# A change to a kernel

A Trainium2 kernel in Tile. Each change is traced through the code before it is run; then its result is given, and at the end why.

## The inputs

From the reference program:

~~~python
D_MODEL = 1024
BATCH = 1
SEQ = 512
DEPTH = 2
HEAD_DIM = 64
BLOCK_Q = 128
ROPE_THETA = 10000.0
LN_EPS = 1e-5
N_SB_HEADS = D_MODEL // (2 * HEAD_DIM)
N_DSA_HEADS = D_MODEL // (2 * HEAD_DIM)
N_IDX_HEADS = 4
IDX_DIM = 64
DSA_TOPK_MAX = 256
N_DIFF_HEADS = D_MODEL // (2 * HEAD_DIM)
DIFF_DIM = HEAD_DIM
D_FF = ((-(-8 * D_MODEL // 3)) + 255) // 256 * 256
SB_W = N_SB_HEADS * HEAD_DIM
DSA_W = N_DSA_HEADS * HEAD_DIM
EVEN_SPLITS = (SB_W, SB_W, SB_W, DSA_W, HEAD_DIM, HEAD_DIM, N_IDX_HEADS * IDX_DIM, IDX_DIM, N_IDX_HEADS)
EVEN_IN = sum(EVEN_SPLITS)
EVEN_OUT = SB_W + DSA_W
DIFF_W = N_DIFF_HEADS * 2 * DIFF_DIM
N_EVEN = (DEPTH + 1) // 2
N_ODD = DEPTH // 2
ALPHA = (2 * DEPTH) ** 0.25
BETA = (8 * DEPTH) ** -0.25
kernel_name = 'hybrid_sb_dsa_diff_block'
F32 = jnp.float32
_drawn_inputs = setup_inputs
def setup_inputs(seed: int = 0) -> dict:
    key = jax.random.key(seed)
    ks = jax.random.split(key, 24)
    def nrm(i, shape, scale):
        return jax.random.normal(ks[i], shape, F32) * scale
    return {
        'x': nrm(0, (BATCH, SEQ, D_MODEL), 1.0),
        'c': nrm(1, (BATCH, D_MODEL), 1.0),
        'positions': jnp.broadcast_to(jnp.arange(SEQ, dtype=jnp.int32), (BATCH, SEQ)),
        'w_mod': nrm(2, (DEPTH, D_MODEL, 6 * D_MODEL), 0.1 * D_MODEL ** -0.5),
        'b_mod': nrm(3, (DEPTH, 6 * D_MODEL), 0.01),
        'w_in_even': nrm(4, (N_EVEN, D_MODEL, EVEN_IN), D_MODEL ** -0.5),
        'w_out_even': nrm(5, (N_EVEN, EVEN_OUT, D_MODEL), BETA * EVEN_OUT ** -0.5),
        'w_in_odd': nrm(6, (N_ODD, D_MODEL, 3 * DIFF_W), D_MODEL ** -0.5),
        'lam_q1': nrm(7, (N_ODD, DIFF_DIM), 0.1),
        'lam_k1': nrm(8, (N_ODD, DIFF_DIM), 0.1),
        'lam_q2': nrm(9, (N_ODD, DIFF_DIM), 0.1),
        'lam_k2': nrm(10, (N_ODD, DIFF_DIM), 0.1),
        'subln_g': 1.0 + nrm(11, (N_ODD, 2 * DIFF_DIM), 0.02),
        'w_out_odd': nrm(12, (N_ODD, DIFF_W, D_MODEL), BETA * DIFF_W ** -0.5),
        'ln_mix_g': 1.0 + nrm(13, (DEPTH, D_MODEL), 0.02),
        'ln_mix_b': nrm(14, (DEPTH, D_MODEL), 0.02),
        'w_gate': nrm(15, (DEPTH, D_MODEL, D_FF), D_MODEL ** -0.5),
        'w_up': nrm(16, (DEPTH, D_MODEL, D_FF), D_MODEL ** -0.5),
        'w_down': nrm(17, (DEPTH, D_FF, D_MODEL), BETA * D_FF ** -0.5),
        'ln_ffn_g': 1.0 + nrm(18, (DEPTH, D_MODEL), 0.02),
        'ln_ffn_b': nrm(19, (DEPTH, D_MODEL), 0.02),
    }
def setup_inputs(seed=0):
    import zlib
    import numpy as np
    out = dict(_drawn_inputs(seed))
    spreads = {}
    factors = {'b_mod': 3.051,
     'lam_q1': 33.536,
     'lam_k1': 52.408,
     'lam_q2': 26.441,
     'lam_k2': 41.327,
     'subln_g': 23.43}
    for name, (base, spread) in spreads.items():
        noise = np.random.default_rng([zlib.crc32(name.encode()), seed]).standard_normal(out[name].shape)
        drawn = base * np.exp(spread * noise) if base else spread * noise
        out[name] = jnp.asarray(drawn.astype(out[name].dtype))
    for name, factor in factors.items():
        out[name] = (out[name] * factor).astype(out[name].dtype)
    return out
~~~

## The kernel

This version passes the check below. Parts that the changes do not touch are left out, as marked.

~~~python
import math
from contextlib import ExitStack
import concourse.bass as bass
import concourse.tile as tile
from concourse import mybir
from concourse._compat import with_exitstack
F32 = mybir.dt.float32
F32R = mybir.dt.float32r
I32 = mybir.dt.int32
AF = mybir.ActivationFunctionType
OP = mybir.AluOpType
AX = mybir.AxisListType
PSUM = bass.MemoryType.PSUM
P = 128
S = 512
D = 1024
KT = D // P
FF = 2816
EPS = 1e-5
ALPHA = 4.0 ** 0.25
NEG = -1e30
TAKEN = -3e38
TAP = None
LAMBDA_INIT = 0.8 - 0.6 * math.exp(-0.3)
TURN_AT = 5
SEGS = [(0, 6), (6, 6), (12, 6), (18, 4)]
HALVES = [(0, 256), (256, 256)]
TWO_PI_A = 6.28125
TWO_PI_B = 0.0019350051879882812
TWO_PI_C = 3.019916050561733e-07
ROUND = 12582912.0
@with_exitstack
def hybrid_kernel(ctx, tc, x, c, positions, w_mod, b_mod, w_in_even, w_out_even, w_in_odd,
                  lam_q1, lam_k1, lam_q2, lam_k2, subln_g, w_out_odd, ln_mix_g, ln_mix_b,
                  w_gate, w_up, w_down, ln_ffn_g, ln_ffn_b, cst, out):
    nc = tc.nc
    pe, act, dve, pool, sp = nc.tensor, nc.scalar, nc.vector, nc.gpsimd, nc.sync
    cp = ctx.enter_context(tc.tile_pool(name="cp", bufs=1))
    sb = ctx.enter_context(tc.tile_pool(name="sb", bufs=1))
    ps = ctx.enter_context(tc.tile_pool(name="ps", bufs=1, space=PSUM))
    def T(tag, shape, dt, bufs, name=None):
        return sb.tile(shape, dt, tag=tag, name=name or tag, bufs=bufs)
    def acc(name="pp"):
        return ps.tile([P, S], F32, tag="pp", name=name, bufs=2)
    def bank(name="z"):
        return ps.tile([P, S], F32, tag="z", name=name, bufs=6)
    def wd(name, dt=F32):
        return T("wd", [P, S], dt, 5, name)
    def ab(name, dt=F32, n=1280):
        return T("ab", [P, 1280], dt, 5, name)[:, :n]
    def r1(name, dt=F32):
        return T("r1", [P, S], dt, 24, name)
    def raw(name="raw"):
        return T("raw", [P, 2048], F32, 2, name)
    ct = cp.tile([P, 2 * P + 2], F32, name="ct")
    sp.dma_start(ct, cst[:, :2 * P + 2])
    ident, swap = ct[:, 0:P], ct[:, P:2 * P]
    inv_col, sign_col = ct[:, 2 * P:2 * P + 1], ct[:, 2 * P + 1:2 * P + 2]
    vr2 = wd("vr2")
    act.dma_start(vr2[65:73, :P], c.rearrange("o (k p) -> (o k) p", p=P))
    for i, v in enumerate((ln_mix_g, ln_mix_b, ln_ffn_g, ln_ffn_b)):
        act.dma_start(vr2[16 * i:16 * i + 16, :P], v.rearrange("l (k p) -> (l k) p", p=P))
    act.dma_start(vr2[64:65, :P], subln_g)
    vr1 = wd("vr1")
    act.dma_start(vr1[:96, :P], b_mod.rearrange("l (k p) -> (l k) p", p=P))
    xa = [cp.tile([P, D], F32, name=f"xa{b}") for b in range(4)]
    for b in range(4):
        act.dma_start(xa[b], x[0, P * b:P * b + P, :])
    ct2 = wd("ct2")
    act.dma_start(ct2, cst[:, 2 * P + 2:6 * P + 2])
    pos_i = wd("pos_i", I32)
    act.dma_start(pos_i, bass.AP(tensor=positions.tensor, offset=positions.offset, ap=[[0, P], [1, S]]))
    lam_in = wd("lam_in")[:, :256].rearrange("p (a b) -> p a b", b=64)
    for i, v in enumerate((lam_q1, lam_k1, lam_q2, lam_k2)):
        act.dma_start(lam_in[:, i, :], bass.AP(tensor=v.tensor, offset=v.offset, ap=[[0, P], [1, 64]]))
    cst_r = cp.tile([P, 5, P], F32R, name="cst_r")
    ident_r, negtri_r, negones_r, bias_sb_r, bias_c_r = (cst_r[:, i, :] for i in range(5))
    bias_c = cp.tile([P, P], F32, name="bias_c")
    ones_m = cp.tile([P, P], F32, name="ones_m")
    dve.memset(ones_m, 1.0)
    mhalf = cp.tile([P, 32], F32, name="mhalf")
    dve.memset(mhalf, -0.5)
    cols1 = cp.tile([P, 96], F32, name="cols1")
    cols2 = cp.tile([P, 96], F32, name="cols2")
    pv = bank("pv")
    pe.transpose(pv[:, :73], vr2[:73, :P], ident[:73, :73])
    dve.tensor_copy(cols2[:, :73], pv[:, :73])
    sc_bc = cp.tile([P, KT, 32], F32, name="sc_bc")
    silu_c = cp.tile([P, KT], F32, name="silu_c")
    act.activation(silu_c, cols2[:, 65:73], AF.Silu)
    dve.tensor_copy(sc_bc, silu_c.unsqueeze(2).to_broadcast([P, KT, 32]))
    pv = bank("pv")
    pe.transpose(pv[:, :96], vr1[:96, :P], ident[:96, :96])
    dve.tensor_copy(cols1, pv[:, :96])
    dve.tensor_copy(ident_r, ident)
    dve.tensor_copy(cst_r[:, 1:5, :].rearrange("p a b -> p (a b)"), ct2)
    dve.tensor_copy(bias_c, ct2[:, 3 * P:4 * P])
    modc = cp.tile([P, 2, 48], F32, name="modc")
    def mod_cols(pm, n, dst, bias):
        s = wd("mods")[:, :n]
        dve.transpose(s, pm)
        dve.tensor_add(dst, s.rearrange("p (m e) -> p m e", e=32)[:, :, 0], bias)
    def quads(t):
        return t.rearrange("k (m q p) -> k q m p", q=4, p=32)
    def mod_start():
        pm = acc("pm")
        for k in range(KT):
            for i in range(2):
                t = ab("wm", n=D)
                sp.dma_start(t, w_mod[0, P * k:P * k + P, D * i:D * i + D])
                for q in range(4):
                    pe.matmul(pm[32 * q:32 * q + 32, 256 * i:256 * i + 256].rearrange("a (m p) -> a m p", p=32), lhsT=sc_bc[:, k, :],
                              rhs=quads(t)[:, q], start=(k == 0 and i == 0), stop=(k == KT - 1), skip_group_check=True)
        mod_cols(pm, S, modc[:, 0, 0:16], cols1[:, 0:16])
    def row_of(v, name):
        t = T("row", [P, D], F32, 2, name)
        sp.dma_start(t, bass.AP(tensor=v.tensor, offset=v.offset, ap=[[0, P], [1, D]]))
        return t
    rows = {}
    def mod_side(l, i):
        if i in (2, 5):
            rows[l, i] = row_of(b_mod[l, D * i:D * i + D], "grow")
        for h in range(2):
            c0 = D * i + S * h
            a = T("wm", [P, S], F32, 3, "macc")
            for k in range(KT):
                t = T("wm", [P, S], F32, 3, "wm")
                sp.dma_start(t, w_mod[l, P * k:P * k + P, c0:c0 + S])
                if k == 0:
                    dve.tensor_scalar(a, t, silu_c[:, 0:1], None, op0=OP.mult)
                else:
                    dve.scalar_tensor_tensor(a, t, silu_c[:, k:k + 1], a, op0=OP.mult, op1=OP.add)
                yield
            pm = acc("pm")
            if i in (2, 5):
                r = rows[l, i][:, S * h:S * h + S]
                pe.matmul(pm, lhsT=ones_m, rhs=a, start=True, stop=True)
                dve.scalar_tensor_tensor(r, pm, 1.0, r, op0=OP.add, op1=OP.add)
            else:
                for q in range(4):
                    pe.matmul(pm[32 * q:32 * q + 32, :P].rearrange("a (m p) -> a m p", p=32), lhsT=ones_m[:, :32], rhs=quads(a)[:, q],
                              start=True, stop=True, skip_group_check=True)
                j = 8 * i + 4 * h
                mod_cols(pm[:, :P], P, modc[:, l, j:j + 4], cols1[:, 48 * l + j:48 * l + j + 4])
    der = cp.tile([P, 18, KT], F32, name="der")
    def mcol(l, i):
        return modc[:, l, 8 * i:8 * i + 8]
    def plus1(j, col):
        dve.tensor_scalar(der[:, j, :], col, 1.0, None, op0=OP.add)
        return der[:, j, :]
    def drain(*gens):
        for g in gens:
            for _ in g:
                pass
    made, filling = set(), [None]
    def need(*tiles):
        while not all(id(t) in made for t in tiles):
            next(filling[0])
    def weave(main, fill, ratio):
        owed = 0.0
        filling[0] = fill
        for cost in main:
            owed += cost * ratio
            while owed > 0:
                got = next(fill, None)
                if got is None:
                    break
                owed -= got
    def chain(*gens):
        for g in gens:
            yield from g
    def beside(main, side, every):
        for i, cost in enumerate(main):
            if i % every == every - 1:
                next(side, None)
            yield cost
    def split_w(src, eng=None):
        n = src.shape[1] * src.shape[2]
        oh, ol = (T(t, [P, 1024], F32R, 4)[:, :n].rearrange("p (k m) -> p k m", m=src.shape[2]) for t in ("wh", "wl"))
        act.activation(oh, src, AF.Copy)
        (eng or dve).tensor_tensor(ol, src, oh, op=OP.subtract)
        return oh, ol
    def mm3(o, a, b, start, stop):
        (ah, al), (bh, bl) = a, b
        pe.matmul(o, lhsT=ah, rhs=bh, start=start, stop=False, skip_group_check=True)
        pe.matmul(o, lhsT=ah, rhs=bl, start=False, stop=False, skip_group_check=True)
        pe.matmul(o, lhsT=al, rhs=bh, start=False, stop=stop, skip_group_check=True)
    hh, hl = [None] * KT, [None] * KT
    def new_h():
        for m in range(KT):
            hh[m] = T("hh", [P, S], F32R, KT)
            hl[m] = T("hl", [P, S], F32R, KT)
    def hk(k, cs):
        return hh[k][:, cs], hl[k][:, cs]
    ALL = slice(0, S)
    def load_cols(w, c0, n):
        t = raw()[:, :KT * n].rearrange("p (k m) -> p k m", m=n)
        sp.dma_start(t, w[:, c0:c0 + n].rearrange("(k p) m -> p k m", p=P))
        return t
    def col_tiles(w, c0, uses):
        for i in range(0, len(uses), 2):
            t = load_cols(w, c0 + P * i, 2 * P)
            for j in range(2):
                yield t[:, :, P * j:P * j + P], uses[i + j]
    def dense(tiles):
        later = None
        for src, use in tiles:
            n = src.shape[-1]
            wh, wl = split_w(src)
            o = acc("po")
            for k in range(KT):
                mm3(o[:n], (wh[:, k, :], wl[:, k, :]), hk(k, ALL), k == 0, k == KT - 1)
                if k == 2 and later:
                    later()
                    later = None
                yield 0.65
            later = use(o)
        if later:
            later()
            yield 0.0
    turn_b = [None]
    def turn_last():
        if turn_b[0]:
            turn_b[0]()
            turn_b[0] = None
    def dense_first(tiles, halves):
        group = [(split_w(src), use, (acc if i < 2 else bank)("pf"), src.shape[-1]) for i, (src, use) in enumerate(tiles)]
        for c0, cn in halves:
            cs = slice(c0, c0 + cn)
            for k in range(KT):
                if k == TURN_AT:
                    turn_last()
                for (wh, wl), use, o, n in group:
                    mm3(o[:n, cs], (wh[:, k, :], wl[:, k, :]), hk(k, cs), k == 0, k == KT - 1)
                yield 0.65 * len(group) * cn / S
        for _, use, o, n in group:
            later = use(o)
            if later:
                later()
    def proj_tokens(w, c0, evac, parts=((0, 1, 2, 3),)):
        ws = []
        for kk in range(0, KT, 4):
            t = raw().rearrange("p (k m) -> p k m", m=S)
            sp.dma_start(t, w[P * kk:P * kk + 4 * P, c0:c0 + S].rearrange("(k p) m -> p k m", p=P))
            for k2 in range(0, 4, 2):
                wh, wl = split_w(t[:, k2:k2 + 2, :])
                ws += [(wh[:, j, :], wl[:, j, :]) for j in range(2)]
        for part in parts:
            os = [bank("pv") for _ in part]
            for k in range(KT):
                if k == TURN_AT:
                    turn_last()
                for b, o in zip(part, os):
                    bs = slice(P * b, P * b + P)
                    mm3(o, hk(k, bs), ws[k], k == 0, k == KT - 1)
                yield 0.65 * len(part)
            for b, o in zip(part, os):
                evac(b, o)
    cos_t = cp.tile([P, S], F32, name="cos_t")
    sin_t = cp.tile([P, S], F32, name="sin_t")
    def rope_tables():
        ang = wd("ang")
        dve.tensor_copy(ang, pos_i)
        dve.tensor_scalar(ang, ang, inv_col, None, op0=OP.mult)
        for t, turn, add in ((sin_t, 0.0, 0.0), (cos_t, 0.25, math.pi / 2)):
            n, r = wd("n"), wd("r")
            dve.tensor_scalar(n, ang, 1.0 / (2 * math.pi), turn, op0=OP.mult, op1=OP.add)
            dve.tensor_scalar(n, n, ROUND, None, op0=OP.add)
# ... lines 269 to 271 left out
            dve.scalar_tensor_tensor(r, n, -TWO_PI_C, r, op0=OP.mult, op1=OP.add)
            dve.tensor_scalar(r, r, add, None, op0=OP.add)
            dve.tensor_scalar(r, r, 3.1415925, -3.1415925, op0=OP.min, op1=OP.max)
            act.activation(t, r, AF.Sin)
        dve.tensor_scalar(sin_t, sin_t, sign_col, None, op0=OP.mult)
    def rope(dst, scale):
        def use(o):
            q = wd("rq")
            act.activation(q, o, AF.Copy, scale=scale)
            def later():
                rot = acc("rot")
                pe.matmul(rot, lhsT=swap, rhs=q, start=True, stop=True)
                t = wd("rt")
                dve.tensor_tensor(t, rot, sin_t, op=OP.mult)
                pool.tensor_tensor(q, q, cos_t, op=OP.mult)
                dve.tensor_tensor(dst, q, t, op=OP.add)
                made.add(id(dst))
            return later
        return use
    def keep(dst, scale=1.0):
        def use(o):
            act.activation(dst, o, AF.Copy, scale=scale)
            made.add(id(dst))
        return use
# ... lines 296 to 303 left out
    def ln_cols(i, g, b, sc, sh):
        G, B = der[:, 2 * i, :], der[:, 2 * i + 1, :]
        dve.scalar_tensor_tensor(G, sc, 1.0, g, op0=OP.add, op1=OP.mult)
        dve.scalar_tensor_tensor(B, sc, 1.0, b, op0=OP.add, op1=OP.mult)
        dve.tensor_tensor(B, B, sh, op=OP.add)
# ... lines 309 to 321 left out
        dve.tensor_scalar(xa[b], xa[b], r, nm, op0=OP.mult, op1=OP.add)
    def turn(bs, cols, g, bb):
        G, B = cols
        n = P * len(bs)
        cs = slice(P * bs[0], P * bs[0] + n)
        if bs[0] == 0:
            new_h()
        per = S // n
        for m0 in range(0, KT, per):
            t = bank("tx")
            for m in range(m0, m0 + per):
                for j, b in enumerate(bs):
                    pe.transpose(t[:, n * (m - m0) + P * j:n * (m - m0) + P * j + P], xa[b][:, P * m:P * m + P], ident)
            for m in range(m0, m0 + per):
                tm = t[:, n * (m - m0):n * (m - m0) + n]
                act.activation(hh[m][:, cs], tm, AF.Identity, scale=G[:, m:m + 1], bias=B[:, m:m + 1])
                h = wd("hf")[:, :n]
                dve.tensor_scalar(h, tm, G[:, m:m + 1], B[:, m:m + 1], op0=OP.mult, op1=OP.add)
                (pool if m % 2 else dve).tensor_tensor(hl[m][:, cs], h, hh[m][:, cs], op=OP.subtract)
        for b in bs:
            if b == 0:
                rows["g"], rows["b"] = row_of(g, "lng"), row_of(bb, "lnb")
            pool.tensor_tensor(xa[b], xa[b], rows["g"], op=OP.mult)
            pool.tensor_tensor(xa[b], xa[b], rows["b"], op=OP.add)
    def norm_to_h(cols, g, b):
        def after(blk, stage):
            if stage == 0:
                ln_block(blk)
            elif blk == 2:
                turn((0, 1), cols, g, b)
            elif blk == 3:
                turn_b[0] = lambda: turn((2, 3), cols, g, b)
        return after
    def rows_w(w, k0, nk, h):
        t = raw()[:, :nk * S].rearrange("p (k m) -> p k m", m=S)
        sp.dma_start(t, w[P * k0:P * k0 + P * nk, S * h:S * h + S].rearrange("(k p) m -> p k m", p=P))
        return t
    def down(w, k0, ops, grow, first):
        nk = len(ops)
        for h in range(2):
            os = [bank("pd") for _ in range(4)]
            for kk in range(0, nk, 2):
                if kk % 4 == 0:
                    t = rows_w(w, k0 + kk, min(4, nk - kk), h)
                wh, wl = split_w(t[:, kk % 4:kk % 4 + 2, :])
                for j in range(2):
                    for b in range(4):
                        bs = slice(P * b, P * b + P)
                        oh, ol = ops[kk + j]
                        mm3(os[b], (oh[:, bs], ol[:, bs]), (wh[:, j, :], wl[:, j, :]), kk + j == 0, kk + j == nk - 1)
                        yield 0.65
            for b in range(4):
                partial(os[b], b, h, grow, first)
    def down_last(w, k0, ops, grow, after):
        assert len(ops) == 4
        ws = {}
# ... lines 378 to 393 left out
    def ffn(l, grow, after):
        pend = None
        for si, (f0, nf) in enumerate(SEGS):
# ... lines 397 to 405 left out
            def gate_use(g):
                def use(o):
                    act.activation(g, o, AF.Silu)
                return use
            for f2 in range(f0, f0 + nf, 2):
                tg = load_cols(w_gate[l], P * f2, 256)
                tu = load_cols(w_up[l], P * f2, 256)
                tiles = []
                for j in range(2):
                    js = slice(P * j, P * j + P)
                    g = wd("sg")
                    tiles += [(tg[:, :, js], gate_use(g)), (tu[:, :, js], up_use(g))]
                if si == 0 and f2 == 0:
                    yield from dense_first(tiles, HALVES)
                else:
                    yield from dense(tiles)
            if pend:
                yield from down(w_down[l], *pend, grow(), si == 1)
            pend = (f0, ops)
        yield from down_last(w_down[l], *pend, grow(), after)
    mod_start()
    xt = [r1("xt") for _ in range(KT)]
    for m in range(KT):
        px = bank("px")
        for b in range(4):
            pe.transpose(px[:, P * b:P * b + P], xa[b][:, P * m:P * m + P], ident)
        (dve.tensor_copy if m % 2 else act.copy)(xt[m], px)
    new_h()
    scp = plus1(12, mcol(0, 1))
    for m in range(KT):
        s1, s2 = scp[:, m:m + 1], mcol(0, 0)[:, m:m + 1]
        act.activation(hh[m], xt[m], AF.Identity, scale=s1, bias=s2)
        dve.tensor_scalar(xt[m], xt[m], s1, s2, op0=OP.mult, op1=OP.add)
        (pool if m % 2 else dve).tensor_tensor(hl[m], xt[m], hh[m], op=OP.subtract)
    rope_tables()
    W = w_in_even[0]
    if TAP:
        TAP(nc,'modc0',modc[:,0,:16]); TAP(nc,'cos',cos_t); TAP(nc,'sin',sin_t)
        for m in range(KT): TAP(nc,f'h0_{m}',hh[m]); TAP(nc,f'l0_{m}',hl[m])
    kix, qix = r1("kix"), [r1("qix") for _ in range(2)]
    vd = cp.tile([P, 4, 68], F32, name="vd")
    vw = wd("vw")
    tk = raw()[:, :KT * P].rearrange("p (k m) -> p k m", m=P)
    for j in range(2):
        sp.dma_start(tk[:, :, 64 * j:64 * j + 64], W[:, 2432:2496].rearrange("(k p) m -> p k m", p=P))
    tq = load_cols(W, 2176, 256)
    tv = raw()[:, :KT * 68].rearrange("p (k m) -> p k m", m=68)
    sp.dma_start(tv[:, :, :64], W[:, 2112:2176].rearrange("(k p) m -> p k m", p=P))
    sp.dma_start(tv[:, :, 64:68], W[:, 2496:2500].rearrange("(k p) m -> p k m", p=P))
    def use_vw(o):
        act.activation(vw[:68, :], o[:68, :], AF.Copy)
    drain(dense_first([(tk, rope(kix, 1.0)), (tq[:, :, 0:P], rope(qix[0], 0.125)), (tq[:, :, P:256], rope(qix[1], 0.125)),
                       (tv, use_vw)], ((0, S),)))
    pv = bank("pv")
    for b in range(4):
        pe.transpose(pv[:, 68 * b:68 * b + 68], vw[:68, P * b:P * b + P], ident[:68, :68])
    dve.tensor_copy(vd.rearrange("p b m -> p (b m)"), pv[:, :272])
    wix = cp.tile([P, 4, 4], F32, name="wix")
    dve.tensor_scalar(wix, vd[:, :, 64:68], 0.5, None, op0=OP.mult)
    if TAP: TAP(nc,'kix',kix); TAP(nc,'qix0',qix[0]); TAP(nc,'vd',vd); TAP(nc,'wix',wix)
    maskb = {0: bias_c_r}
    scores = {}
    def index_scores():
        for i in range(3, 0, -1):
            n = P * (i + 1)
            sc = r1("score")[:, :n]
            scores[i] = sc
            dve.memset(sc[:, :P * i], 0.0)
# ... lines 474 to 497 left out
    oT = [None] * 8
    def put_o(hp, o):
        a, b = r1("o_h", F32R), r1("o_l", F32R)
        act.activation(a, o, AF.Copy)
        dve.tensor_tensor(b, o, a, op=OP.subtract)
        oT[hp] = (a, b)
    STRIP = ((0, 0, 0, 512), (1, 0, 512, 384), (2, 0, 1024, 256), (1, 384, 896, 128))
    SPAN = ((0, 0, 512), (1, 512, 1024), (2, 1024, 1280))
    def sb_heads(qk):
        Z, WT = {}, {}
        def scores_of(h):
            q, k = qk[h // 2]
            need(q, k)
            pb = 64 * (h % 2)
            z = Z[h] = [bank("za"), bank("zb"), bank("zc")]
            for s, (i, f, _, n) in enumerate(STRIP):
                pe.matmul(z[i][:, f:f + n], lhsT=k[pb:pb + 64, P * s:P * s + P], rhs=q[pb:pb + 64, P * s:S],
                          start=(f == 0), stop=False, skip_group_check=True)
                pe.matmul(z[i][:, f:f + P], lhsT=ident_r, rhs=bias_sb_r, start=False, stop=True, skip_group_check=True)
            l, hi, lo = ab("l"), ab("hi", F32R), ab("lo", F32R)
            for i, a, b in SPAN:
                zi, e = z[i][:, :b - a], slice(a, b)
                act.activation(l[:, e], zi, AF.Abs)
                act.activation(l[:, e], l[:, e], AF.Exp, scale=-1.0)
                act.activation(l[:, e], l[:, e], AF.Ln, bias=1.0)
                dve.scalar_tensor_tensor(l[:, e], zi, 0.0, l[:, e], op0=OP.max, op1=OP.add)
                dve.tensor_copy(hi[:, e], l[:, e])
                pool.tensor_tensor(lo[:, e], l[:, e], hi[:, e], op=OP.subtract)
            WT[h] = hi, lo
            return 2.3
        def suffix(h):
            z, (hi, lo) = Z[h], WT[h]
            for s in (0, 1, 3, 2):
                i, f, _, n = STRIP[s]
                for s2 in range(s, 4):
                    _, _, c2, n2 = STRIP[s2]
                    for op in (hi, lo):
                        pe.matmul(z[i][:, f + n - n2:f + n], lhsT=negtri_r if s2 == s else negones_r,
                                  rhs=op[:, c2:c2 + n2], start=False, stop=True, skip_group_check=True)
            w = ab("w")
            for i, a, b in SPAN:
                act.activation(w[:, a:b], z[i][:, :b - a], AF.Exp)
            WT[h] = w
            return 2.1
        def mix(hp):
            o = Z[2 * hp + 1][0]
            for j in range(2):
                h = 2 * hp + j
                for s, (_, _, c0, n) in enumerate(STRIP):
                    pe.matmul(o[64 * j:64 * j + 64, S - n:S], lhsT=v_sb[s][:, 64 * h:64 * h + 64], rhs=WT[h][:, c0:c0 + n],
                              start=(s == 0), stop=(s == 3), skip_group_check=True)
            put_o(hp, o)
            return 4.2
        yield scores_of(0)
        yield scores_of(1)
        for hp in range(4):
            yield suffix(2 * hp)
            if hp < 3:
                yield scores_of(2 * hp + 2)
            yield suffix(2 * hp + 1)
            yield mix(hp)
            if hp < 3:
                yield scores_of(2 * hp + 3)
    def softmax_rows(i, q, k, pb, e, ssum, mask):
        n = P * (i + 1)
        z = bank("zq")[:, :n]
        pe.matmul(z, lhsT=q[pb:pb + 64, P * i:P * i + P], rhs=k[pb:pb + 64, :n], start=True, stop=False, skip_group_check=True)
        pe.matmul(z[:, n - mask.shape[1]:], lhsT=ident_r, rhs=mask, start=False, stop=True, skip_group_check=True)
        nm = T("nm", [P, 1], F32, 8)
        dve.tensor_reduce(nm, z, axis=AX.X, op=OP.max, negate=True)
        act.activation(e, z, AF.Exp, bias=nm, accum_out=ssum)
    def transposed(e, i, eng):
# ... lines 570 to 578 left out
        return a
    def pipeline(units, stages):
        st = [{} for _ in units]
        last = max(lag for _, lag in stages)
        for t in range(len(units) + last):
            for f, lag in stages:
                u = t - lag
                if 0 <= u < len(units):
                    yield f(units[u], st[u])
    def dsa_heads(qd, kd):
        O = {}
        def one(u, st):
            h, i = u
            e = st["e"] = ab("e", n=P * (i + 1))
            ss = T("ss", [P, 2], F32, 8)
            softmax_rows(i, qd[h // 2], kd, 64 * (h % 2), e, ss[:, 0:1], maskb[i])
            dve.reciprocal(ss[:, 1:2], ss[:, 0:1])
            dve.tensor_scalar(e, e, ss[:, 1:2], None, op0=OP.mult)
            return 0.27 * (i + 1)
        def two(u, st):
            h, i = u
            st["t"] = transposed(st["e"], i, act if i > 1 else dve)
            return 0.11 * (i + 1)
        def three(u, st):
            h, i = u
            pb = 64 * (h % 2)
            if (h // 2) not in O:
                O[h // 2] = bank("o_dsa")
            o = O[h // 2]
            for s in range(i + 1):
                pe.matmul(o[pb:pb + 64, P * i:P * i + P], lhsT=vd[:, s, :64], rhs=st["t"][:, P * s:P * s + P],
                          start=(s == 0), stop=(s == i), skip_group_check=True)
            if h % 2 and i == 3:
                put_o(4 + h // 2, o)
            return 0.22 * (i + 1)
        yield from pipeline([(h, i) for h in range(8) for i in range(4)], ((one, 0), (two, 1), (three, 2)))
    qk_sb = [(r1("q_sb"), r1("k_sb")) for _ in range(4)]
    kd, qd = None, []
    def even_rest():
        nonlocal kd
        for hp in range(1, 4):
            if hp % 2 == 0:
                t[0] = load_cols(W, 128 * hp, 256), load_cols(W, 512 + 128 * hp, 256)
            js = slice(P * (hp % 2), P * (hp % 2) + P)
            yield from dense([(t[0][0][:, :, js], keep(qk_sb[hp][0], 0.125)), (t[0][1][:, :, js], keep(qk_sb[hp][1]))])
        tk = raw()[:, :KT * P].rearrange("p (k m) -> p k m", m=P)
        for j in range(2):
            sp.dma_start(tk[:, :, 64 * j:64 * j + 64], W[:, 2048:2112].rearrange("(k p) m -> p k m", p=P))
        kd = r1("kd")
        for hp in range(4):
            qd.append(r1("q_dsa"))
        yield from dense(chain([(tk, rope(kd, 1.0))], col_tiles(W, 1536, [rope(q, 0.125) for q in qd])))
    drain(index_scores())
    topk = top_keys()
    drain(beside(proj_tokens(W, 1024, evac_v), topk, 1))
    t = [(load_cols(W, 0, 256), load_cols(W, 512, 256))]
    drain(beside(dense([(t[0][0][:, :, 0:P], keep(qk_sb[0][0], 0.125)), (t[0][1][:, :, 0:P], keep(qk_sb[0][1]))]), topk, 2))
    rest = beside(even_rest(), topk, 2)
    mods0 = chain(mod_side(0, 2), mod_side(0, 3), mod_side(0, 4))
    weave(beside(sb_heads(qk_sb), mods0, 1), beside(rest, mods0, 3), 1.2)
    drain(rest)
    for _ in topk:
        pass
    if TAP:
        for m in range(1,4): TAP(nc,f'maskb{m}',maskb[m])
    drain(mods0)
    rest = down(w_out_even[0], 0, oT[:4], rows[0, 2], True)
    weave(dsa_heads(qd, kd), rest, 0.6)
    drain(rest)
    if TAP:
        for m in range(KT): TAP(nc,f'o0_{m}',oT[m][0])
    cols = ln_cols(0, cols2[:, 0:8], cols2[:, 16:24], mcol(0, 4), mcol(0, 3))
    drain(down_last(w_out_even[0], 4, oT[4:], rows[0, 2], norm_to_h(cols, ln_mix_g[0], ln_mix_b[0])))
    cols1c = []
    def mods_ffn0():
        yield from mod_side(0, 5)
        yield from mod_side(1, 0)
        yield from mod_side(1, 1)
        yield from mod_side(1, 3)
        yield from mod_side(1, 4)
    mods = mods_ffn0()
    def after_ffn0(blk, stage):
        if not cols1c:
            drain(mods)
            cols1c.append(norm_to_h(ln_cols(1, cols2[:, 32:40], cols2[:, 48:56], mcol(1, 1), mcol(1, 0)), ln_ffn_g[0], ln_ffn_b[0]))
        cols1c[0](blk, stage)
    drain(beside(ffn(0, lambda: rows[0, 5], after_ffn0), mods, 4))
    W = w_in_odd[0]
    lam = cp.tile([P, 8], F32, name="lam")
    for i in range(2):
        pr = wd("lam_p")[:, :64]
        dve.tensor_tensor(pr, lam_in[:, 2 * i, :], lam_in[:, 2 * i + 1, :], op=OP.mult)
        dve.tensor_reduce(lam[:, i:i + 1], pr, axis=AX.X, op=OP.add)
        act.activation(lam[:, 2 + i:3 + i], lam[:, i:i + 1], AF.Exp)
    dve.tensor_tensor(lam[:, 4:5], lam[:, 2:3], lam[:, 3:4], op=OP.subtract)
    dve.tensor_scalar(lam[:, 5:6], lam[:, 4:5], LAMBDA_INIT, None, op0=OP.add)
    lam_c = lam[:, 5:6]
    sub_g = cp.tile([P, 1], F32, name="sub_g")
    dve.tensor_scalar(sub_g, cols2[:, 64:65], 1.0 - LAMBDA_INIT, None, op0=OP.mult)
    v_od = {}
    def evac_vo(h2):
        def evac(b, o):
            v_od[b, h2] = r1("v_od")
            act.activation(v_od[b, h2], o, AF.Copy)
        return evac
    drain(proj_tokens(W, 2048, evac_vo(0), ((0, 1), (2, 3))))
    drain(proj_tokens(W, 2048 + S, evac_vo(1)))
    def diff_heads(qk):
        O = {}
        def one(u, st):
            h, i = u
            q, k = qk[h]
            need(q, k)
            n = P * (i + 1)
            es = [ab("e", n=512)[:, :n] for _ in range(2)]
            ss, rr = T("ss", [P, 2], F32, 8), T("rr", [P, 2], F32, 8)
            for cc in range(2):
                softmax_rows(i, q, k, 64 * cc, es[cc], ss[:, cc:cc + 1], bias_c_r)
            dve.reciprocal(rr, ss)
            dve.tensor_tensor(rr[:, 1:2], rr[:, 1:2], lam_c, op=OP.mult)
            dve.tensor_scalar(es[1], es[1], rr[:, 1:2], None, op0=OP.mult)
            dve.scalar_tensor_tensor(es[0], es[0], rr[:, 0:1], es[1], op0=OP.mult, op1=OP.subtract)
            st["e"] = es[0]
            return 0.43 * (i + 1) + 0.1
        def two(u, st):
            h, i = u
            st["t"] = transposed(st["e"], i, act)
            return 0.11 * (i + 1)
        def three(u, st):
            h, i = u
            if h not in O:
                O[h] = bank("o_df")
            o = O[h]
            for s in range(i + 1):
                pe.matmul(o[:, P * i:P * i + P], lhsT=st["t"][:, P * s:P * s + P], rhs=v_od[s, h // 4][:, P * (h % 4):P * (h % 4) + P],
                          start=(s == 0), stop=(s == i), skip_group_check=True)
            if i == 3:
                oc = wd("oc")
                dve.tensor_scalar(oc, o, 2.0 ** 64, -2.0 ** 64, op0=OP.min, op1=OP.max)
                sq = wd("sq")
                act.activation(sq, oc, AF.Square, scale=1.0 / 16)
                r = T("st", [P, 4, 4], F32, 2)
                dve.tensor_reduce(r[:, 0, :], sq.rearrange("p (i e) -> p i e", e=P), axis=AX.X, op=OP.add)
                dve.tensor_scalar(r[:, 1, :], r[:, 0, :], 2.0 ** 120, None, op0=OP.is_lt)
                dve.tensor_scalar(r[:, 2, :], r[:, 0, :], 2.0 ** 121, 2.0, op0=OP.min, op1=OP.mult)
                dve.tensor_scalar(r[:, 2, :], r[:, 2, :], EPS, None, op0=OP.add)
                pool.tensor_tensor(r[:, 3, :], r[:, 2, :], mhalf[:, :4], op=OP.pow)
                dve.tensor_tensor(r[:, 3, :], r[:, 3, :], r[:, 1, :], op=OP.mult)
                on = st["on"] = wd("on")
                dve.tensor_tensor(on.rearrange("p (i e) -> p i e", e=P), o.rearrange("p (i e) -> p i e", e=P),
                                  r[:, 3, :].unsqueeze(2).to_broadcast([P, 4, P]), op=OP.mult)
            return 0.22 * (i + 1)
        def four(u, st):
            h, i = u
            if i < 3:
                return 0.0
            po = bank("po")
            for j in range(4):
                pe.transpose(po[:, P * j:P * j + P], st["on"][:, P * j:P * j + P], ident)
            of = wd("of")
            dve.tensor_scalar(of, po, sub_g, None, op0=OP.mult)
            a, b = r1("o_h", F32R), r1("o_l", F32R)
            act.activation(a, of, AF.Copy)
            pool.tensor_tensor(b, of, a, op=OP.subtract)
            oT[h] = (a, b)
            return 0.43
        yield from pipeline([(h, i) for h in range(8) for i in range(4)], ((one, 0), (two, 1), (three, 2), (four, 4)))
    qk_od = [(r1("q_od"), r1("k_od")) for _ in range(8)]
    def odd_rest(h0, h1):
        for h in range(h0, h1):
            if h % 2 == 0:
                t[0] = load_cols(W, P * h, 256), load_cols(W, D + P * h, 256)
            js = slice(P * (h % 2), P * (h % 2) + P)
            yield from dense([(t[0][0][:, :, js], rope(qk_od[h][0], 0.125)), (t[0][1][:, :, js], rope(qk_od[h][1], 1.0))])
    mods1 = mod_side(1, 2)
    oT = [None] * 8
    drain(odd_rest(0, 1))
    rest = beside(odd_rest(1, 8), mods1, 4)
    def odd_fill():
        yield from rest
        drain(mods1)
        yield from down(w_out_odd[0], 0, oT[:4], rows[1, 2], True)
    rest2 = odd_fill()
    weave(diff_heads(qk_od), rest2, 1.5)
    drain(rest2)
    if TAP:
        for m in range(KT): TAP(nc,f'o1_{m}',oT[m][0])
    cols = ln_cols(2, cols2[:, 8:16], cols2[:, 24:32], mcol(1, 4), mcol(1, 3))
    drain(down_last(w_out_odd[0], 4, oT[4:], rows[1, 2], norm_to_h(cols, ln_mix_g[1], ln_mix_b[1])))
    def finish(b, stage):
        if stage:
            return
        r, nm = ln_rows(b)
        if b == 0:
            rows["g"], rows["b"] = row_of(ln_ffn_g[1], "lng"), row_of(ln_ffn_b[1], "lnb")
        for h in range(2):
            cs = slice(S * h, S * h + S)
            e = pool if h else dve
            t = xa[b][:, cs]
            act.activation(t, t, AF.Identity, scale=r, bias=nm)
# ... lines 779 to 782 left out
_INS = ['x', 'c', 'positions', 'w_mod', 'b_mod', 'w_in_even', 'w_out_even', 'w_in_odd', 'lam_q1', 'lam_k1',
        'lam_q2', 'lam_k2', 'subln_g', 'w_out_odd', 'ln_mix_g', 'ln_mix_b', 'w_gate', 'w_up', 'w_down',
        'ln_ffn_g', 'ln_ffn_b']
def shape_constants():
# ... lines 787 to 798 left out
    a[:, 2 * P] = np.tile(inv, 4)
    a[:, 2 * P + 1] = np.where((i % 64) < 32, -1.0, 1.0)
    return a
def build(tc, args):
    hybrid_kernel(tc, *args)
def kernel(**inputs):
# ... lines 805 to 809 left out
    for name in _INS:
        a = _np.ascontiguousarray(inputs[name])
        arrays[f"in_{name}_dram"] = a
        args.append(nc.dram_tensor(f"in_{name}_dram", a.shape, mybir.dt.from_np(a.dtype), kind="ExternalInput").ap())
    a = shape_constants()
    arrays["in_cst_dram"] = a
    args.append(nc.dram_tensor("in_cst_dram", a.shape, F32, kind="ExternalInput").ap())
    args.append(nc.dram_tensor("out_0_dram", (1, S, D), F32, kind="ExternalOutput").ap())
# ... lines 818 to 822 left out
~~~

## The check

Each version is built for the chip and then run in the instruction-level simulator with its race detector on. The run must end, and the outputs must be finite and agree with the reference within bounds. A version can fail by a data race, a semaphore race, a deadlock, NaN or inf, wrong values, a read of memory that it has not written, or a refusal by the build. The simulator fills memory that was never written with NaN and refuses most reads of bytes that still belong to an earlier tile. Tile gives a tile its slot at its first write; tiles of one tag take their slots in the order in which the code first writes them, while other ready work may be reordered; a deadlock over slots is found when the kernel is built.

## Change 1, to the kernel above

~~~diff
--- before.py
+++ after.py
@@ -23,6 +23,9 @@
 TAP = None
 LAMBDA_INIT = 0.8 - 0.6 * math.exp(-0.3)
 TURN_AT = 5
+SB_FILL = 0.85
+DSA_FILL = 0.75
+DIFF_FILL = 1.5
 SEGS = [(0, 6), (6, 6), (12, 6), (18, 4)]
 HALVES = [(0, 256), (256, 256)]
 TWO_PI_A = 6.28125
@@ -53,26 +56,24 @@
     def raw(name="raw"):
         return T("raw", [P, 2048], F32, 2, name)
     ct = cp.tile([P, 2 * P + 2], F32, name="ct")
+    crow = cp.tile([KT, P], F32, name="crow")
+    sp.dma_start(crow, c.rearrange("o (k p) -> (o k) p", p=P))
     sp.dma_start(ct, cst[:, :2 * P + 2])
     ident, swap = ct[:, 0:P], ct[:, P:2 * P]
     inv_col, sign_col = ct[:, 2 * P:2 * P + 1], ct[:, 2 * P + 1:2 * P + 2]
-    vr2 = wd("vr2")
-    act.dma_start(vr2[65:73, :P], c.rearrange("o (k p) -> (o k) p", p=P))
-    for i, v in enumerate((ln_mix_g, ln_mix_b, ln_ffn_g, ln_ffn_b)):
-        act.dma_start(vr2[16 * i:16 * i + 16, :P], v.rearrange("l (k p) -> (l k) p", p=P))
-    act.dma_start(vr2[64:65, :P], subln_g)
-    vr1 = wd("vr1")
-    act.dma_start(vr1[:96, :P], b_mod.rearrange("l (k p) -> (l k) p", p=P))
     xa = [cp.tile([P, D], F32, name=f"xa{b}") for b in range(4)]
     for b in range(4):
-        act.dma_start(xa[b], x[0, P * b:P * b + P, :])
+        sp.dma_start(xa[b], x[0, P * b:P * b + P, :])
+    vr1 = wd("vr1")
+    pool.dma_start(vr1[:96, :P], b_mod.rearrange("l (k p) -> (l k) p", p=P))
+    vr2 = wd("vr2")
+    for i, v in enumerate((ln_mix_g, ln_mix_b, ln_ffn_g, ln_ffn_b)):
+        pool.dma_start(vr2[16 * i:16 * i + 16, :P], v.rearrange("l (k p) -> (l k) p", p=P))
+    pool.dma_start(vr2[64:65, :P], subln_g)
+    pos_i = wd("pos_i", I32)
+    pool.dma_start(pos_i, bass.AP(tensor=positions.tensor, offset=positions.offset, ap=[[0, P], [1, S]]))
     ct2 = wd("ct2")
-    act.dma_start(ct2, cst[:, 2 * P + 2:6 * P + 2])
-    pos_i = wd("pos_i", I32)
-    act.dma_start(pos_i, bass.AP(tensor=positions.tensor, offset=positions.offset, ap=[[0, P], [1, S]]))
-    lam_in = wd("lam_in")[:, :256].rearrange("p (a b) -> p a b", b=64)
-    for i, v in enumerate((lam_q1, lam_k1, lam_q2, lam_k2)):
-        act.dma_start(lam_in[:, i, :], bass.AP(tensor=v.tensor, offset=v.offset, ap=[[0, P], [1, 64]]))
+    pool.dma_start(ct2, cst[:, 2 * P + 2:6 * P + 2])
     cst_r = cp.tile([P, 5, P], F32R, name="cst_r")
     ident_r, negtri_r, negones_r, bias_sb_r, bias_c_r = (cst_r[:, i, :] for i in range(5))
     bias_c = cp.tile([P, P], F32, name="bias_c")
@@ -81,17 +82,19 @@
     mhalf = cp.tile([P, 32], F32, name="mhalf")
     dve.memset(mhalf, -0.5)
     cols1 = cp.tile([P, 96], F32, name="cols1")
-    cols2 = cp.tile([P, 96], F32, name="cols2")
-    pv = bank("pv")
-    pe.transpose(pv[:, :73], vr2[:73, :P], ident[:73, :73])
-    dve.tensor_copy(cols2[:, :73], pv[:, :73])
+    cols2 = cp.tile([P, 65], F32, name="cols2")
     sc_bc = cp.tile([P, KT, 32], F32, name="sc_bc")
     silu_c = cp.tile([P, KT], F32, name="silu_c")
-    act.activation(silu_c, cols2[:, 65:73], AF.Silu)
+    pv = bank("pv")
+    pe.transpose(pv[:, :KT], crow, ident[:KT, :KT])
+    act.activation(silu_c, pv[:, :KT], AF.Silu)
     dve.tensor_copy(sc_bc, silu_c.unsqueeze(2).to_broadcast([P, KT, 32]))
     pv = bank("pv")
     pe.transpose(pv[:, :96], vr1[:96, :P], ident[:96, :96])
     dve.tensor_copy(cols1, pv[:, :96])
+    pv = bank("pv")
+    pe.transpose(pv[:, :65], vr2[:65, :P], ident[:65, :65])
+    dve.tensor_copy(cols2, pv[:, :65])
     dve.tensor_copy(ident_r, ident)
     dve.tensor_copy(cst_r[:, 1:5, :].rearrange("p a b -> p (a b)"), ct2)
     dve.tensor_copy(bias_c, ct2[:, 3 * P:4 * P])
@@ -102,16 +105,34 @@
         dve.tensor_add(dst, s.rearrange("p (m e) -> p m e", e=32)[:, :, 0], bias)
     def quads(t):
         return t.rearrange("k (m q p) -> k q m p", q=4, p=32)
-    def mod_start():
-        pm = acc("pm")
-        for k in range(KT):
-            for i in range(2):
-                t = ab("wm", n=D)
-                sp.dma_start(t, w_mod[0, P * k:P * k + P, D * i:D * i + D])
+    der = cp.tile([P, 18, KT], F32, name="der")
+    def mod_start(c4):
+        pm = acc("pm")[:, :P]
+        w = w_mod[0].rearrange("(k p) (j c) -> p k j c", p=P, j=6)
+        for k0 in range(0, KT, 2):
+            t = ab("wm", n=D).rearrange("p (k j c) -> p k j c", k=2, j=2)
+            for k in range(2):
+                sp.dma_start(t[:, k], w[:, k0 + k, 0:2, 256 * c4:256 * c4 + 256])
+            for k in range(2):
+                v = t[:, k].rearrange("k j (m q p) -> k q (j m) p", q=4, p=32)
                 for q in range(4):
-                    pe.matmul(pm[32 * q:32 * q + 32, 256 * i:256 * i + 256].rearrange("a (m p) -> a m p", p=32), lhsT=sc_bc[:, k, :],
-                              rhs=quads(t)[:, q], start=(k == 0 and i == 0), stop=(k == KT - 1), skip_group_check=True)
-        mod_cols(pm, S, modc[:, 0, 0:16], cols1[:, 0:16])
+                    pe.matmul(pm[32 * q:32 * q + 32, :].rearrange("a (m p) -> a m p", p=32), lhsT=sc_bc[:, k0 + k, :], rhs=v[:, q],
+                              start=(k0 + k == 0), stop=(k0 + k == KT - 1), skip_group_check=True)
+        s = wd("mods")[:, :P]
+        dve.transpose(s, pm)
+        for j in range(2):
+            m = 8 * j + 2 * c4
+            dve.tensor_add(modc[:, 0, m:m + 2], s.rearrange("p (j m e) -> p j m e", j=2, e=32)[:, j, :, 0], cols1[:, m:m + 2])
+        dve.tensor_scalar(der[:, 12, 2 * c4:2 * c4 + 2], modc[:, 0, 8 + 2 * c4:10 + 2 * c4], 1.0, None, op0=OP.add)
+    def h_start(m):
+        px = bank("px")
+        for b in range(4):
+            pe.transpose(px[:, P * b:P * b + P], xa[b][:, P * m:P * m + P], ident)
+        t = r1("xt")
+        s1, s2 = der[:, 12, m:m + 1], modc[:, 0, m:m + 1]
+        act.activation(hh[m], px, AF.Identity, scale=s1, bias=s2)
+        dve.tensor_scalar(t, px, s1, s2, op0=OP.mult, op1=OP.add)
+        (pool if m % 2 else dve).tensor_tensor(hl[m], t, hh[m], op=OP.subtract)
     def row_of(v, name):
         t = T("row", [P, D], F32, 2, name)
         sp.dma_start(t, bass.AP(tensor=v.tensor, offset=v.offset, ap=[[0, P], [1, D]]))
@@ -142,7 +163,6 @@
                               start=True, stop=True, skip_group_check=True)
                 j = 8 * i + 4 * h
                 mod_cols(pm[:, :P], P, modc[:, l, j:j + 4], cols1[:, 48 * l + j:48 * l + j + 4])
-    der = cp.tile([P, 18, KT], F32, name="der")
     def mcol(l, i):
         return modc[:, l, 8 * i:8 * i + 8]
     def plus1(j, col):
@@ -223,13 +243,15 @@
         if turn_b[0]:
             turn_b[0]()
             turn_b[0] = None
-    def dense_first(tiles, halves):
+    def dense_first(tiles, halves, before=None):
         group = [(split_w(src), use, (acc if i < 2 else bank)("pf"), src.shape[-1]) for i, (src, use) in enumerate(tiles)]
         for c0, cn in halves:
             cs = slice(c0, c0 + cn)
             for k in range(KT):
                 if k == TURN_AT:
                     turn_last()
+                if before:
+                    before(k)
                 for (wh, wl), use, o, n in group:
                     mm3(o[:n, cs], (wh[:, k, :], wl[:, k, :]), hk(k, cs), k == 0, k == KT - 1)
                 yield 0.65 * len(group) * cn / S
@@ -272,8 +294,10 @@
             dve.scalar_tensor_tensor(r, n, -TWO_PI_C, r, op0=OP.mult, op1=OP.add)
             dve.tensor_scalar(r, r, add, None, op0=OP.add)
             dve.tensor_scalar(r, r, 3.1415925, -3.1415925, op0=OP.min, op1=OP.max)
-            act.activation(t, r, AF.Sin)
+            last = act.activation(t, r, AF.Sin)
         dve.tensor_scalar(sin_t, sin_t, sign_col, None, op0=OP.mult)
+        with tc.issue_after(last.ins):
+            act.preload_act_table_set("natural_log_exp_and_others")
     def rope(dst, scale):
         def use(o):
             q = wd("rq")
@@ -336,13 +360,17 @@
                 tm = t[:, n * (m - m0):n * (m - m0) + n]
                 act.activation(hh[m][:, cs], tm, AF.Identity, scale=G[:, m:m + 1], bias=B[:, m:m + 1])
                 h = wd("hf")[:, :n]
-                dve.tensor_scalar(h, tm, G[:, m:m + 1], B[:, m:m + 1], op0=OP.mult, op1=OP.add)
+                act.activation(h, tm, AF.Identity, scale=G[:, m:m + 1], bias=B[:, m:m + 1])
                 (pool if m % 2 else dve).tensor_tensor(hl[m][:, cs], h, hh[m][:, cs], op=OP.subtract)
-        for b in bs:
-            if b == 0:
-                rows["g"], rows["b"] = row_of(g, "lng"), row_of(bb, "lnb")
-            pool.tensor_tensor(xa[b], xa[b], rows["g"], op=OP.mult)
-            pool.tensor_tensor(xa[b], xa[b], rows["b"], op=OP.add)
+        if bs[-1] == 3:
+            scaled.append((g, bb))
+    scaled = []
+    def residual():
+        g, b = scaled.pop()
+        g, b = row_of(g, "lng"), row_of(b, "lnb")
+        for blk in range(4):
+            pool.tensor_tensor(xa[blk], xa[blk], g, op=OP.mult)
+            pool.tensor_tensor(xa[blk], xa[blk], b, op=OP.add)
     def norm_to_h(cols, g, b):
         def after(blk, stage):
             if stage == 0:
@@ -417,31 +445,16 @@
                     tiles += [(tg[:, :, js], gate_use(g)), (tu[:, :, js], up_use(g))]
                 if si == 0 and f2 == 0:
                     yield from dense_first(tiles, HALVES)
+                    residual()
                 else:
                     yield from dense(tiles)
             if pend:
                 yield from down(w_down[l], *pend, grow(), si == 1)
             pend = (f0, ops)
         yield from down_last(w_down[l], *pend, grow(), after)
-    mod_start()
-    xt = [r1("xt") for _ in range(KT)]
-    for m in range(KT):
-        px = bank("px")
-        for b in range(4):
-            pe.transpose(px[:, P * b:P * b + P], xa[b][:, P * m:P * m + P], ident)
-        (dve.tensor_copy if m % 2 else act.copy)(xt[m], px)
+    W = w_in_even[0]
     new_h()
-    scp = plus1(12, mcol(0, 1))
-    for m in range(KT):
-        s1, s2 = scp[:, m:m + 1], mcol(0, 0)[:, m:m + 1]
-        act.activation(hh[m], xt[m], AF.Identity, scale=s1, bias=s2)
-        dve.tensor_scalar(xt[m], xt[m], s1, s2, op0=OP.mult, op1=OP.add)
-        (pool if m % 2 else dve).tensor_tensor(hl[m], xt[m], hh[m], op=OP.subtract)
     rope_tables()
-    W = w_in_even[0]
-    if TAP:
-        TAP(nc,'modc0',modc[:,0,:16]); TAP(nc,'cos',cos_t); TAP(nc,'sin',sin_t)
-        for m in range(KT): TAP(nc,f'h0_{m}',hh[m]); TAP(nc,f'l0_{m}',hl[m])
     kix, qix = r1("kix"), [r1("qix") for _ in range(2)]
     vd = cp.tile([P, 4, 68], F32, name="vd")
     vw = wd("vw")
@@ -454,8 +467,13 @@
     sp.dma_start(tv[:, :, 64:68], W[:, 2496:2500].rearrange("(k p) m -> p k m", p=P))
     def use_vw(o):
         act.activation(vw[:68, :], o[:68, :], AF.Copy)
+    def before(k):
+        if k % 2 == 0:
+            mod_start(k // 2)
+            h_start(k)
+            h_start(k + 1)
     drain(dense_first([(tk, rope(kix, 1.0)), (tq[:, :, 0:P], rope(qix[0], 0.125)), (tq[:, :, P:256], rope(qix[1], 0.125)),
-                       (tv, use_vw)], ((0, S),)))
+                       (tv, use_vw)], ((0, S),), before))
     pv = bank("pv")
     for b in range(4):
         pe.transpose(pv[:, 68 * b:68 * b + 68], vw[:68, P * b:P * b + P], ident[:68, :68])
@@ -589,6 +607,7 @@
         O = {}
         def one(u, st):
             h, i = u
+            need(kd, qd[h // 2])
             e = st["e"] = ab("e", n=P * (i + 1))
             ss = T("ss", [P, 2], F32, 8)
             softmax_rows(i, qd[h // 2], kd, 64 * (h % 2), e, ss[:, 0:1], maskb[i])
@@ -611,11 +630,10 @@
             if h % 2 and i == 3:
                 put_o(4 + h // 2, o)
             return 0.22 * (i + 1)
-        yield from pipeline([(h, i) for h in range(8) for i in range(4)], ((one, 0), (two, 1), (three, 2)))
+        yield from pipeline([(h, i) for h in range(8) for i in range(4)], ((one, 0), (two, 2), (three, 3)))
     qk_sb = [(r1("q_sb"), r1("k_sb")) for _ in range(4)]
-    kd, qd = None, []
+    kd, qd = r1("kd"), [r1("q_dsa") for _ in range(4)]
     def even_rest():
-        nonlocal kd
         for hp in range(1, 4):
             if hp % 2 == 0:
                 t[0] = load_cols(W, 128 * hp, 256), load_cols(W, 512 + 128 * hp, 256)
@@ -624,9 +642,6 @@
         tk = raw()[:, :KT * P].rearrange("p (k m) -> p k m", m=P)
         for j in range(2):
             sp.dma_start(tk[:, :, 64 * j:64 * j + 64], W[:, 2048:2112].rearrange("(k p) m -> p k m", p=P))
-        kd = r1("kd")
-        for hp in range(4):
-            qd.append(r1("q_dsa"))
         yield from dense(chain([(tk, rope(kd, 1.0))], col_tiles(W, 1536, [rope(q, 0.125) for q in qd])))
     drain(index_scores())
     topk = top_keys()
@@ -635,15 +650,18 @@
     drain(beside(dense([(t[0][0][:, :, 0:P], keep(qk_sb[0][0], 0.125)), (t[0][1][:, :, 0:P], keep(qk_sb[0][1]))]), topk, 2))
     rest = beside(even_rest(), topk, 2)
     mods0 = chain(mod_side(0, 2), mod_side(0, 3), mod_side(0, 4))
-    weave(beside(sb_heads(qk_sb), mods0, 1), beside(rest, mods0, 3), 1.2)
-    drain(rest)
+    rest = beside(rest, mods0, 3)
+    weave(beside(sb_heads(qk_sb), mods0, 1), rest, SB_FILL)
     for _ in topk:
         pass
     if TAP:
         for m in range(1,4): TAP(nc,f'maskb{m}',maskb[m])
-    drain(mods0)
-    rest = down(w_out_even[0], 0, oT[:4], rows[0, 2], True)
-    weave(dsa_heads(qd, kd), rest, 0.6)
+    def even_fill(rest):
+        yield from rest
+        drain(mods0)
+        yield from down(w_out_even[0], 0, oT[:4], rows[0, 2], True)
+    rest = even_fill(rest)
+    weave(dsa_heads(qd, kd), rest, DSA_FILL)
     drain(rest)
     if TAP:
         for m in range(KT): TAP(nc,f'o0_{m}',oT[m][0])
@@ -665,6 +683,9 @@
     drain(beside(ffn(0, lambda: rows[0, 5], after_ffn0), mods, 4))
     W = w_in_odd[0]
     lam = cp.tile([P, 8], F32, name="lam")
+    lam_in = wd("lam_in")[:, :256].rearrange("p (a b) -> p a b", b=64)
+    for i, v in enumerate((lam_q1, lam_k1, lam_q2, lam_k2)):
+        sp.dma_start(lam_in[:, i, :], bass.AP(tensor=v.tensor, offset=v.offset, ap=[[0, P], [1, 64]]))
     for i in range(2):
         pr = wd("lam_p")[:, :64]
         dve.tensor_tensor(pr, lam_in[:, 2 * i, :], lam_in[:, 2 * i + 1, :], op=OP.mult)
@@ -682,6 +703,7 @@
             act.activation(v_od[b, h2], o, AF.Copy)
         return evac
     drain(proj_tokens(W, 2048, evac_vo(0), ((0, 1), (2, 3))))
+    residual()
     drain(proj_tokens(W, 2048 + S, evac_vo(1)))
     def diff_heads(qk):
         O = {}
@@ -690,7 +712,8 @@
             q, k = qk[h]
             need(q, k)
             n = P * (i + 1)
-            es = [ab("e", n=512)[:, :n] for _ in range(2)]
+            e = ab("e", n=1024)
+            es = [e[:, S * j:S * j + n] for j in range(2)]
             ss, rr = T("ss", [P, 2], F32, 8), T("rr", [P, 2], F32, 8)
             for cc in range(2):
                 softmax_rows(i, q, k, 64 * cc, es[cc], ss[:, cc:cc + 1], bias_c_r)
@@ -742,7 +765,7 @@
             pool.tensor_tensor(b, of, a, op=OP.subtract)
             oT[h] = (a, b)
             return 0.43
-        yield from pipeline([(h, i) for h in range(8) for i in range(4)], ((one, 0), (two, 1), (three, 2), (four, 4)))
+        yield from pipeline([(h, i) for h in range(8) for i in range(4)], ((one, 0), (two, 2), (three, 3), (four, 5)))
     qk_od = [(r1("q_od"), r1("k_od")) for _ in range(8)]
     def odd_rest(h0, h1):
         for h in range(h0, h1):
@@ -759,7 +782,7 @@
         drain(mods1)
         yield from down(w_out_odd[0], 0, oT[:4], rows[1, 2], True)
     rest2 = odd_fill()
-    weave(diff_heads(qk_od), rest2, 1.5)
+    weave(diff_heads(qk_od), rest2, DIFF_FILL)
     drain(rest2)
     if TAP:
         for m in range(KT): TAP(nc,f'o1_{m}',oT[m][0])
~~~

### Trace

1. Hunks in order.
 - Constants SB_FILL, DSA_FILL and DIFF_FILL are added.
 - Loads: a new `crow` [8,128] in `cp`; `xa` moves to sp; `vr1`, `vr2`, `pos_i` and `ct2` (tag "wd", 5 slots) move to pool; the `lam_in` load moves to the odd layer.
 - `cols2` shrinks to 65 columns and silu is taken from a PSUM bank.
 - `mod_start(c4)` makes a quarter of the modulation per call, using `acc("pm")` (tag "pp", 2 slots), "ab" tiles, a "wd" tile, `modc` and `der[:,12]`; `h_start(m)` uses a "z" bank and an "r1" tile.
 - `dense_first` gets `before`, called inside its k loop; `rope_tables` preloads an act table.
 - `turn` computes `h` on act, and the scaling of `xa` moves to `residual()`, called in `ffn` and in the odd layer.
 - The even layer: `kd`, `qd` are made early, `need` is added, `even_fill` carries the rest, and lags become 2 and 3.
 - The odd layer: `e` becomes one "ab" tile, lags become 2, 3 and 5.

2. `crow` and silu. `sp.dma_start(crow, ...)` fills all 8 partitions of 128 columns. `pe.transpose(pv[:, :KT], crow, ident[:KT, :KT])` gives [128,8], and `act.activation(silu_c, pv[:, :KT], AF.Silu)` reads exactly those 8 columns. ScalarE may read PSUM. `cols2` has 65 columns, filled by the transpose of `vr2[:65]`; rows 0 to 63 come from four 16-row loads and row 64 from `subln_g`. The former 65:73 columns are no longer read by silu. Closed by `dve.tensor_copy(cols2, pv[:, :65])`.

3. "wd" at the start. The written order is `vr1`, `vr2`, `pos_i`, `ct2`, then `ang` and `n`, `r` from `rope_tables`, then "mods". Does a sixth tile wait on something later? `vr1` and `vr2` end at their transposes, and `ct2` ends at `dve.tensor_copy(bias_c, ct2[:, 3 * P:4 * P])`, none of which needs a later "wd" tile. These slots come free.

4. Shapes in `mod_start(c4)`. `w` is [128, 8, 6, 1024]; the slice `w[:, k0 + k, 0:2, 256 * c4:256 * c4 + 256]` is [128,2,256], and `t[:, k]` is [128,2,256] inside 1024 columns. For `v`, each j has 256 = 2 x 4 x 32 columns, so m steps 128, j steps 256, and (j m) is one dimension of 4 at step 128. `v[:, q]` is [128,4,32], matching the 32-row, 128-column output. For c4 = 1 the addition writes `modc` columns 2,3 and 10,11, and `der[:, 12, 2:4]`. `start` is true only for k0 + k = 0; each quadrant has its own first matmul, which by the Trainium skill's PSUM page clears the bits of the bank in that quadrant only. The values are sound.

5. Does `h_start` read what has been written? `h_start(2)` reads `der[:, 12, 2:3]` and `modc[:, 0, 2:3]`, both written by `mod_start(1)`; `h_start(7)` reads column 7, written by `mod_start(3)`. Names and columns match. So `hh[2]` and `hl[2]` truly depend on the second call, `hh[4]` on the third and `hh[6]` on the fourth.

6. PSUM slots in the first projection. `acc` is `ps.tile([P, S], F32, tag="pp", name=name, bufs=2)`, so "pm" and "pf" share two slots whatever their names. `dense_first` builds its group with `(acc if i < 2 else bank)("pf")`: tiles 0 and 1 (the `kix` and `qix[0]` outputs) are "pp", tiles 2 and 3 are "z". Do the two "pp" outputs and the new "pm" fit together? By hand, with slots A and B:
 - k = 0: `before(0)` runs `mod_start(0)`, whose first matmul gives pm0 slot A. It ends with `dve.transpose(s, pm)`, after which A can be freed. `h_start(0)` and `h_start(1)` follow. Then `mm3(o[:n, cs], ...)` first writes pf0, which takes B, and pf1, which takes A once pm0 is released.
 - k = 1: `before(1)` does nothing; pf0 and pf1 accumulate.
 - k = 2: `before(2)` runs `mod_start(1)`. Its pm1 is the fourth "pp" tile to be first written. A and B are held by pf1 and pf0.

7. Can pf0 or pf1 be released before pm1 is written? Their accessors run through the matmuls of k = 7, with `stop` at `k == KT - 1`, and then `later = use(o)`, where `rope` does `act.activation(q, o, AF.Copy, scale=scale)`. The matmuls of k = 2 read `hk(2, cs)`, which is `hh[2]` and `hl[2]`. By step 5 those need `der[:, 12, 2:3]`, which needs `dve.transpose(s, pm)` of pm1, which needs pm1's matmuls, which need slot A or B. The ring is closed: pm1 waits for a release of pf0 or pf1, and that release waits for pm1.

8. Could the scheduler escape by writing pm1 earlier? Tiles of one tag take slots in the order in which the code first writes them: pm0, pf0, pf1, pm1. Other ready work may move, but pm1 may not take a slot ahead of pf0 and pf1. The `acc("pf")` calls come before the loop, but a slot is given at first write, so that only settles that pm0 comes first. Were slots given at the call instead, pf0 and pf1 would hold both from the outset and pm0 would already be stuck. Both readings end in the ring.

9. Could the group use fewer "pp" slots? The tile list passed holds four entries (`tk`, two halves of `tq`, `tv`), so i = 0 and 1 both take `acc`. Halves is `((0, S),)`, one pass over all k, so no earlier release exists. The earlier version ran `mod_start()` to its end before `dense_first`, so its one pm was gone by then; the removed order was what kept the demand at two.

10. The remaining places, briefly.
 - "z" banks in the same loop: pf2 and pf3 hold two of six, and the `px` banks cycle through the rest.
 - `split_w` of four tiles fills the four "wh" and four "wl" slots; the three `raw` tiles turn over through two slots, since the splits do not need `hh`.
 - `residual()` after `dense_first` in `ffn`: `turn_last()` runs at k = 5 of the first half, so `scaled` holds one entry by then. The first `proj_tokens` of the odd layer turns the second half too, before its `residual()`.
 - `need(kd, qd[h // 2])` is met through `made.add(id(dst))` in `rope`, pulled from `filling[0]`, which `weave` sets to the `even_fill` generator.
 - The diff `e` tile uses columns 0 to 511 and 512 to 1023 of 1280.
 - `preload_act_table_set` is a builder call whose rules the Trainium skill does not say; nothing visible speaks against it.
 - The bodies of `index_scores`, `top_keys` and `transposed` are partly left out and are not needed for the finding.

11. Weighing. The slot ring of steps 6 and 7 is certain on every schedule, since it rests on data dependence and two fixed slots, and it arises in the first projection, while slots are being assigned. No race or value error found would be met earlier. The forecast is a deadlock over the "pp" slots, found when the kernel is built.

Verdict before the run: it deadlocks (chance of passing: 3 in 100).

### Result

The version deadlocked.

~~~text
DeadlockException: Deadlock detected!
Tile pm_283 (needed by I-287, InstMatmult from kernel.py::119) is waiting for a slot of tag 'pp' of pool 'ps' (bufs=2); all of that tag's slots are held by pf_175, pf_180.
Tile wm_387 (needed by I-388, InstDMACopy from kernel.py::115) is waiting for a slot of tag 'ab' of pool 'sb' (bufs=5); all of that tag's slots are held by wm_284, wm_295, wm_306, wm_317, wm_376.
Tile px_517 (needed by I-518, InstMatmult from kernel.py::130) is waiting for a slot of tag 'z' of pool 'ps' (bufs=6); all of that tag's slots are held by pf_185, pf_190, px_333, px_342, px_425, px_434.
Tile wh_676 (needed by I-678, InstActivation from kernel.py::200) is waiting for a slot of tag 'wh' (without tag= or offset=, a tile's tag is its name) of pool 'sb' (bufs=4); all of that tag's slots are held by wh_171, wh_176, wh_181, wh_186.
Tile raw_826 (needed by I-827, InstDMACopy from kernel.py::218) is waiting for a slot of tag 'raw' (without tag= or offset=, a tile's tag is its name) of pool 'sb' (bufs=2); all of that tag's slots are held by raw_674, raw_684.
Tile lng_3374 (needed by I-3375, InstDMACopy from kernel.py::138) is waiting for a slot of tag 'row' of pool 'sb' (bufs=2); all of that tag's slots are held by grow_3151, grow_946.
Tile macc_1324 (needed by I-1327, InstTensorScalarPtr from kernel.py::151) is waiting for a slot of tag 'wm' of pool 'sb' (bufs=3); all of that tag's slots are held by macc_1162, macc_948, wm_1325.
If the tiles on a line above must be live at the same time, raise bufs= for their tag or give some of them another tag.
  line 841, in kernel: with tile.TileContext(nc) as tc:
~~~

## Trying a fix

Steps 6 and 7 found this fault. `pm_283` is the second quarter's modulation tile, and `pf_175` and `pf_180` are the first two projection outputs, which hold both slots of tag `pp`. The tile has to leave that tag; `z` has six slots and only two long holders.

~~~diff
--- before.py
+++ after.py
@@ -108,5 +108,5 @@
     der = cp.tile([P, 18, KT], F32, name="der")
     def mod_start(c4):
-        pm = acc("pm")[:, :P]
+        pm = bank("pm")[:, :P]
         w = w_mod[0].rearrange("(k p) (j c) -> p k j c", p=P, j=6)
         for k0 in range(0, KT, 2):
~~~

Tag `z` then holds two "pf" outputs, leaving four slots for "pm" and "px"; each of these is released by reads that need no later bank, so the ring opens. No PSUM is added. The main remaining risk is `residual()`: a "grow" row can hold one of two `row` slots, so `lnb` needs the slot of `lng`, which frees only if the four multiplications run before the additions. They are independent, so this should hold. Left-out lines are a smaller risk. Chance of passing: 82 in 100.

The patched version passed the check.

The run confirms the forecast: moving pm to tag `z` opens the ring, and neither the banks of `z` nor the two `row` slots used by `residual()` block the build; the patched version was not run on a chip. The patch cures the fault. It keeps every part of the change and gives up only one turning bank of `z` while a pm is live. Taking the first two "pf" tiles from `bank` is another place to mend, untested.

## Why change 1 failed

By the rule under "The check", a tile takes its slot at its first write, and tiles of one tag are first written in the order of the code. So the second pm comes after both "pf" tiles of `acc` and cannot pass them. What protected these lines before was order: `mod_start()` ran to its end before `dense_first`, so its one pm was released before the accumulators filled the tag.

On a chip. The build stops while the instructions are being ordered, so no program exists and nothing reaches a chip.

The trace in hindsight. The forecast before the first run was right, by the real cause. Steps 6 and 7 decided it: pm1 as fourth "pp" tile, held out by pf0 and pf1. The pass of the patched version settles for the simulator the doubts of step 10: the "z" banks, now with pm added, `residual()`, `need(kd, qd[h // 2])` and `preload_act_table_set`.

To carry over. When a producer is moved inside a loop whose accumulators stay live throughout, count the slots of the tag that both use: a temporary on a fully held tag that feeds those accumulators closes a ring.
